# A change to a kernel

A Trainium2 kernel in raw Bass. Each change is traced through the code before it is run; then its result is given, and at the end why.

## The inputs

From the reference program:

~~~python
D_MODEL = 1024
BATCH = 1
SEQ = 1024
DEPTH = 1
CHUNK = 64
EPS = 1e-6
D_MIX = D_MODEL
CONV_K = 4
SSD_HEADS = 8
SSD_HEAD_DIM = 64
SSD_DIM = SSD_HEADS * SSD_HEAD_DIM
SSD_GROUPS = 2
SSD_STATE = 128
SSD_CONV_DIM = SSD_DIM + 2 * SSD_GROUPS * SSD_STATE
ATT_HEADS = 4
ATT_KV_HEADS = 2
ATT_HEAD_DIM = 64
ATT_DIM = ATT_HEADS * ATT_HEAD_DIM
ATT_KV_DIM = ATT_KV_HEADS * ATT_HEAD_DIM
WINDOW = 128
WIN_CHUNKS = WINDOW // CHUNK
GDN_HEADS = 4
GDN_HEAD_K = 64
GDN_HEAD_V = 64
GDN_KDIM = GDN_HEADS * GDN_HEAD_K
GDN_DIM = GDN_HEADS * GDN_HEAD_V
GDN_CONV_DIM = 2 * GDN_KDIM + GDN_DIM
FF = ((8 * D_MODEL // 3 + 255) // 256) * 256
IN_SIZES = (ATT_DIM, ATT_KV_DIM, ATT_KV_DIM,
            SSD_DIM, SSD_CONV_DIM, SSD_HEADS,
            GDN_CONV_DIM, GDN_DIM, GDN_HEADS, GDN_HEADS)
IN_COLS = sum(IN_SIZES)
GRID_W = 64
HEAD_DIM = 64
N_Q_HEADS = 8
N_KV_HEADS = 2
GQA_GROUP = N_Q_HEADS // N_KV_HEADS
ATTN_WIDTH = N_Q_HEADS * HEAD_DIM
Q_BLOCK = 128
CHUNK_2 = 128
def setup_inputs(seed=0):
    out = dict(first_inputs(seed))
    for name, value in second_inputs(seed + 1).items():
        if name != "x":
            out[name + "_2"] = value
    return out
def setup_inputs(seed=0):
    import zlib
    import numpy as np
    out = dict(_drawn_inputs(seed))
    spreads = {}
    factors = {'attn_sinks': 64.0,
     'ssd_conv_b': 5.304,
     'gdn_dt_bias': 33.688,
     'gdn_norm_w': 3.557,
     'norm_gain_2': 3.81,
     'q_gain_2': 8.0,
     'k_gain_2': 8.0,
     'ln_v_gain_2': 8.0,
     'ln_v_bias_2': 33.575,
     'b_spatial_2': 8.0,
     'b_merge_2': 8.0,
     'gdn_A_log': 8.0}
    for name, (base, spread) in spreads.items():
        noise = np.random.default_rng([zlib.crc32(name.encode()), seed]).standard_normal(out[name].shape)
        drawn = base * np.exp(spread * noise) if base else spread * noise
        out[name] = __import__('jax').numpy.asarray(drawn.astype(out[name].dtype))
    for name, factor in factors.items():
        out[name] = (out[name] * factor).astype(out[name].dtype)
    return out
~~~

## The kernel

This version passes the check below. Parts that the changes do not touch are left out, as marked.

~~~python
from contextlib import ExitStack
from itertools import islice
import numpy as np
import concourse.bass as bass
from concourse import mybir
F32 = mybir.dt.float32
F32R = mybir.dt.float32r
BF16 = mybir.dt.bfloat16
I32 = mybir.dt.int32
ALU = mybir.AluOpType
ACT = mybir.ActivationFunctionType
AX = mybir.AxisListType.X
P = 128
T = 1024
NT = T // P
D = 1024
KD = D // P
# ... lines 18 to 27 left out
    ident = np.eye(P)
    upper = (i[:, None] <= i[None, :]).astype(float)
# ... lines 30 to 40 left out
    inv = (10000.0 ** (-np.arange(0, 32, 2, dtype=np.float32) / 32)).astype(np.float32)
# ... lines 42 to 44 left out
    st = np.stack([-sin, sin], 2).reshape(T, 64)
    two = [np.tile(m, (1, 2)).reshape(NT, P, 2 * 64).transpose(1, 0, 2).reshape(P, NT * P) for m in (ct, st)]
    return np.ascontiguousarray(c1), np.ascontiguousarray(np.concatenate(two, 1).astype(np.float32))
C_ID, C_UP, C_BLK, C_B32, C_LV, C_NEG, C_ALI = 0, 128, 256, 384, 512, 768, 896
C_END = C_ALI + 4 * 256
# ... lines 50 to 53 left out
        for s, kind in enumerate(kinds):
# ... lines 55 to 84 left out
    for _, _, _, _, parts, _ in DOWN:
# ... lines 86 to 93 left out
    for kind, j in [("v2", 0), ("ga", 0)] + [("vi", j) for j in range(4)] + [("ga", 1), ("u2", 0), ("u2", 1)]:
        second(kind, j)
    for kind, j in MERGED:
# ... lines 97 to 103 left out
NORMED = (3, 6, 7)
MERGED = [("u2", 2), ("gb", 0), ("gb", 2), ("ga", 2)] + [(kind, j) for j in (6, 4, 2, 0) for kind in ("sga", "sgb")]
# ... lines 106 to 109 left out
MUL = (0, 3, 1, 2, 4, 6, 5)
# ... lines 111 to 136 left out
def schedule(units):
# ... lines 138 to 142 left out
    def run(kinds, after=lambda kd: []):
        for kd in kinds:
            if kd not in begun:
                s.append(("unit", by[kd]))
            s.extend([x for d, x in late if d <= 0])
            late[:] = [(d - 1, x) for d, x in late if d > 0] + list(after(kd))
# ... lines 149 to 162 left out
    steps = iter(range(31))
    s += [("sa", 0), ("as", 0), ("sg", 0), ("sa", 1), ("yo", 0)]
    for c in range(NT):
# ... lines 166 to 172 stand in the diff
    assert next(steps, None) is None
    def at(kind, c, lv=None):
        return [(kind, c if lv is None else (c, lv))] if 0 <= c < NT else []
# ... lines 176 to 182 stand in the diff
    s += tk("wo", (0, 0, 1), (0, 1, 1), (0, 2, 0), (0, 2, 1), (0, 3, 0), (0, 3, 1))
# ... lines 184 to 215 left out
    for m in range(pairs):
# ... lines 217 to 219 left out
        s += [("a2v", (m, 3))] + exps(2 * m + 5) + scores(2 * m + 6)
# ... lines 221 to 234 stand in the diff
    for j in range(0, 8, 2):
        run([("ya", j), ("ya", j + 1)])
# ... lines 237 to 247 left out
def products_of(item):
    kind, a = item
    made = {"sa": ["bc0", "bc1"], "rk": ["kT", "qT"], "rj": ["kq0", "kq1"]}
    if kind in made:
# ... lines 252 to 255 left out
        return ["x", "t"] if a[1] == 5 else ["t"]
# ... lines 257 to 263 stand in the diff
    unit_of = {u["kind"]: n for n, u in enumerate(units)}
# ... lines 265 to 270 left out
    for it in sched:
        for key in products_of(it):
# ... lines 273 to 275 left out
    for it in sched:
        kind, j = it
# ... lines 278 to 308 left out
        before = sorted({bank_last[b] for b in range(b0, b0 + width) if b in bank_last})
# ... lines 310 to 316 left out
    for x, it in enumerate(sched):
        kind, j = it
        if kind in ("unit", "half"):
# ... lines 320 to 330 left out
    for it in sched:
        kind, j = it
        if kind in ("unit", "half", "tk"):
# ... lines 334 to 355 left out
        jobs.append(dict(key=key, slot=s0, user=user, freed=[jobs[x]["user"] for x in freed]))
# ... lines 357 to 369 left out
    for it in sched:
# ... lines 371 to 375 left out
        key = jobs[n]["key"]
        return "dve" if isinstance(key, tuple) and key[0] == "dm" and key[1] in (1, 2, 6) else "pool"
    def weight_op(n):
        key = jobs[n]["key"]
        return DOWN[key[1]][3] if key[0] == "dm" else (ADD, ADD, None, None, ADD, SUB, SUB)[MUL[key[1]]]
    def sum_maker(n):
        key = jobs[n]["key"]
# ... lines 383 to 387 left out
        key, who = jobs[n]["key"], sum_maker(n)
# ... lines 389 to 402 left out
    for it in sched:
# ... lines 404 to 415 left out
    x_blocks = nc.dram_tensor("x_blocks", [2, P, 1024], F32).ap()
    ctx = ExitStack()
    with ctx:
        def sem(name):
            return ctx.enter_context(nc.semaphore(name))
        def sbuf(name, shape, kb, dt=F32):
            return nc.alloc_sbuf_tensor_at(name, [P] + list(shape), dt, offset=SBUF_BASE + int(kb * 1024), align_bytes=8)
        hT = [sbuf("h_hi", [KD, T], 0, F32R), sbuf("h_lo", [KD, T], 32, F32R)]
# ... lines 424 to 428 left out
        con = sbuf("con", [C_END], 96)
        ident = con[:, C_ID:C_ID + P]
        upper = con[:, C_UP:C_UP + P]
# ... lines 432 to 441 left out
        ss = sbuf("ss", [NT], 106.75)
        rs = sbuf("rs", [NT], 106.8125)
        nv = sbuf("nv", [64], 106.875)
        nt_ = sbuf("nt_", [64], 107.125)
        mean = sbuf("mean", [NT], 107.375)
# ... lines 447 to 454 left out
        BC = sbuf("BC", [4, T], 108)
        xs = sbuf("xs", [NT, 512], 124)
        Bt = sbuf("Bt", [NT, 256], 140)
        qkv = sbuf("qkv", [NT, 768], 148)
# ... lines 459 to 461 left out
        da = sbuf("da", [NT, 12], 193.5)
        nacs = sbuf("nacs", [NT, 12], 193.875)
        eacs = sbuf("eacs", [NT, 12], 194.25)
# ... lines 465 to 484 left out
        cd = sbuf("cd", [NT, 12], 220.75)
# ... lines 486 to 491 left out
        Eg = [sbuf(f"Eg{i}", [4, P], 48 + 2 * i) for i in range(2)]
# ... lines 493 to 498 stand in the diff
        Sst = sbuf("Sst", [512], 60)
# ... lines 500 to 504 left out
        uw = [sbuf(f"uw{i}", [512], 48 + 2 * i) for i in range(2)]
# ... lines 506 to 524 left out
        sg = [sbuf(f"sg{i}", [T], 204 + 4 * i) for i in range(2)]
        m1, m4, m3, ca = (sbuf(x, [512], 97 + 2 * i) for i, x in enumerate(("m1", "m4", "m3", "ca")))
        cb, cf = sbuf("cb", [512], 212), sbuf("cf", [512], 214)
        wsum = [sbuf(f"wsum{i}", [512], (216, 218, 210)[i]) for i in range(3)]
        bsum = [m1, m4, m3, ca]
# ... lines 530 to 534 left out
        aoT = sbuf("aoT", [4, T], 108)
# ... lines 536 to 548 left out
        PT = [[sbuf(f"PT{i}_{k}", [512], 196 + 4 * i + 2 * k, F32R) for k in range(2)] for i in range(4)]
        ot = sbuf("ot", [512], 212)
# ... lines 551 to 556 stand in the diff
        vm = vv[:].rearrange("p c (i n) -> p c i n", i=4)
        uT = sbuf("uT", [4, T], 188)
        gaT0 = sbuf("gaT0", [T], 218.75)
        gaT1 = sbuf("gaT1", [T], 212)
        wsr = sbuf("wsr", [8, P], 196)
        lnp = sbuf("lnp", [2, 512], 200)
        wsT = sbuf("wsT", [8, P], 204)
        bsp = sbuf("bsp", [4, P], 208)
        lsq = sbuf("lsq", [512], 220)
# ... lines 566 to 576 left out
        con_loaded, rest_loaded, small_loaded = sem("con_loaded"), sem("rest_loaded"), sem("small_loaded")
        x_loaded = [sem(f"x_loaded{i}") for i in range(NT)]
        raw_loaded = [sem(f"raw_loaded{i}") for i in range(4)]
        w_split = sem("w_split")
        pool_hi = sem("pool_hi")
        gemm_done = [sem(f"gemm_done{i}") for i in range(4)]
        gemm_read = [sem(f"gemm_read{i}") for i in range(4)]
        side_done = [sem(f"side_done{i}") for i in range(4)]
# ... lines 585 to 601 stand in the diff
        sig_in = [sem(f"sig_in{i}") for i in range(len(RELOADS))]
        x1_out, x1_in = sem("x1_out"), [sem(f"x1_in{i}") for i in range(2)]
        res_loaded, gain_loaded, rope_loaded, ln_loaded, x2_in, out_stored = (
            sem(x) for x in ("res_loaded", "gain_loaded", "rope_loaded", "ln_loaded", "x2_in",
# ... lines 606 to 609 left out
        def unit_done(eng, n):
            kd = units[n]["kind"] if not isinstance(n, tuple) else (None,)
            if isinstance(n, tuple) and n[0] == "dm":
                _, i, x = n
# ... lines 614 to 659 left out
        def gemm_product(eng, n):
            eng.wait_ge(gemm_done[gemm_use[n][1]], gemm_use[n][2])
        def gemm_consumed(eng, n):
            eng.wait_ge(gemm_read[gemm_use[n][1]], gemm_use[n][2])
# ... lines 664 to 714 left out
        def pair_of(kd, k):
            b11, b12, b21, b22 = ((k + 4 * i, slice(512 * t, 512 * t + 512)) for i in range(2) for t in range(2))
            return [(b11, b22, ALU.add), (b21, b11, ALU.subtract), (b12, b22, ALU.subtract), (b21, b22, ALU.add), (b12, b11, ALU.add)][kd]
# ... lines 718 to 761 left out
        def side_product(eng, key):
            p = prod[key]
            eng.wait_ge(side_done[p % 4], p // 4 + 1)
            return S[p % 4]
        def side_consumed(eng, key):
            p = prod[key]
            eng.wait_ge(side_read[p % 4], p // 4 + 1)
# ... lines 769 to 776 left out
            def frees(self, ins, key):
                p = prod[key]
                ins.then_inc(side_read[p % 4], 1)
                self.eng.wait_ge(side_read[p % 4], p // 4 + 1)
# ... lines 781 to 791 left out
        def hslice(c):
            return slice(c * P, (c + 1) * P)
        def widen(ap, n):
            return ap.unsqueeze(2).to_broadcast([P, ap.shape[1], n])
        def h64(x):
            return x.rearrange("p (h d) -> p h d", d=64)
        def four(b):
            return b[:].rearrange("p (h n) -> p h n", h=4)
# ... lines 800 to 802 left out
        def over(ap, m):
            return ap.unsqueeze(1).to_broadcast([P, m, ap.shape[1]])
# ... lines 805 to 841 left out
        def _(sp):
# ... lines 843 to 886 left out
            sp.dma_start(bias16[:, 12:16], bcast(a["gdn_dt_bias"], 4)).then_inc(small_loaded, 16)
            sp.dma_start(alog[:, 0:8], bcast(a["ssd_A_log"], 8)).then_inc(small_loaded, 16)
            sp.dma_start(alog[:, 8:12], bcast(a["gdn_A_log"], 4)).then_inc(small_loaded, 16)
            sp.dma_start(dskip[:], bcast(a["ssd_D"], 8)).then_inc(small_loaded, 16)
            s = a["attn_sinks"]
            for p in range(2):
                sp.dma_start(sinkb[:, 2 * p:2 * p + 2], bass.AP(s.tensor, s.offset + p, [[0, P], [2, 2]]), allow_slow_non_contiguous=True).then_inc(small_loaded, 16)
            sp.dma_start(con[:, P:], a["con1"][:, P:]).then_inc(rest_loaded, 16)
            for w in range(2, len(ws)):
                if w == rec_weight:
                    load_z(0)
                    load_z(1)
                    for c in range(NT):
                        side_consumed(sp, (("rj", c), "kq1"))
                        for b in range(4):
                            r = slice(32 * b, 32 * b + 32)
                            sp.dma_start(a_blocks[c, :, b].rearrange("h j i -> j h i"), SQ[c][r, :, 0, r]).then_inc(a_out, 16)
                    sp.wait_ge(a_out, 16 * 4 * NT)
                    sp.dma_start(AB[:], a_blocks.rearrange("c h b j i -> (c h b) j i")).then_inc(a_in, 16)
                    for c in range(2, NT):
                        load_z(c)
                    sp.wait_ge(N["inv_done"], 1)
# ... lines 909 to 919 stand in the diff
                    part = int(w == down0 + 12)
                    if part == 0:
                        sp.wait_ge(f_out, 16 * len(spilled))
                    gemm_product(sp, (last_up, 6 if part else 4))
                    for key, n in sorted(spilled.items(), key=lambda x: x[1]):
                        if n // 8 == part:
                            sp.dma_start(f_at[key][:], f_dram[n]).then_inc(f_in[part], 16)
                load_weights(w)
            sp.wait_ge(out_stored, 16 * NT)
        @block.gpsimd
        def _(pool):
            step = Steps(pool, N["pool_step"])
            gp = nc.gpsimd
            begun = set()
            split_hi = [0]
            def split(n):
# ... lines 936 to 950 left out
                gp.tensor_scalar(hi[:], raw[key % 4][:], 1.0, 0.0, ALU.mult, ALU.add).then_inc(pool_hi, 1)
                split_hi[0] += 1
                pool.wait_ge(pool_hi, split_hi[0])
                gp.tensor_tensor(lo[:], raw[key % 4][:], hi[:], ALU.subtract).then_inc(w_split, 1)
# ... lines 955 to 957 left out
            for it in sched:
# ... lines 959 to 967 left out
                elif kind == "dsq" and j != (1, 1):
                    t, h = j
                    pool.wait_ge(gain_loaded, 32)
                    for pair in range(2):
                        pool.wait_ge(N["sq_part"], 16 + 8 * t + 4 * h + 2 * pair + 2)
# ... lines 973 to 993 stand in the diff
                        side_consumed(pool, (it, k))
                        step(gp.tensor_tensor(hT[1][:, k, t], hfull[:, k, t], hT[0][:, k, t], ALU.subtract), "low_ready")
                elif kind == "pa":
                    c, z = j, j % 2
                    if c == 0:
                        pool.wait_ge(N["init_done"], 1)
                        pool.wait_ge(N["eacs_ready"], 1)
                        for q in range(14):
# ... lines 1002 to 1007 stand in the diff
                    step(gp.tensor_tensor(h64(kb[z][:]), h64(qkv[:, c, 256:512]), widen(beta[:, c, :], 64), ALU.mult), "rec_kb")
# ... lines 1009 to 1042 left out
        def _(pe):
            mm, tr = nc.tensor.matmul, nc.tensor.transpose
            def bank(key):
                p = prod[key]
                if p >= 4:
                    pe.wait_ge(side_read[p % 4], p // 4)
                return S[p % 4]
            def done(last, key):
                last.then_inc(side_done[prod[key] % 4], 1)
# ... lines 1052 to 1135 left out
            def mul(j):
# ... lines 1137 to 1141 left out
                for k in range(4):
                    if j[0] == unit_of["gate", 2] and MUL[j[1]] not in (1, 4):
                        pe.wait_ge(N["comb_lo"], {3: 1, 0: 5, 2: 9, 6: 13, 5: 17}[MUL[j[1]]] + k)
                    if j[0] == first_merged and MUL[j[1]] in (0, 3, 2):
                        pe.wait_ge(N["c2_lo"], {0: 1, 3: 5, 2: 9}[MUL[j[1]]] + k)
                    if j[0] == first_merged and MUL[j[1]] in (6, 5):
                        pe.wait_ge(N["c3_lo"], {6: 1, 5: 5}[MUL[j[1]]] + k)
                    b = mul_operand(j[1], k, units[j[0]]["kind"] in MERGED)
                    mm(o, hi[:, k, :], b[0], start=k == 0, stop=False)
                    mm(o, hi[:, k, :], b[1], start=False, stop=False)
                    last = mm(o, lo[:, k, :], b[0], start=False, stop=k == 3)
# ... lines 1153 to 1159 left out
            for it in sched:
# ... lines 1161 to 1192 left out
                elif kind == "mx":
# ... lines 1194 to 1196 left out
                    for k in range(KD):
                        b = bank((it, k))
                        for i in range(4):
                            c = 4 * j + i
                            src = atts[:, c, hslice(k)] if k < 2 else xs[:, c, hslice(k - 2)] if k < 6 else qkv[:, c, hslice(k - 6)]
                            last = tr(b[:, hslice(i)], src, ident)
                        done(last, (it, k))
                elif kind == "smT":
                    gemm_consumed(pe, unit_of["sm", 0])
                    b = bank((it, 0))
                    src = stage_of(("sm", 0))[1]
# ... lines 1208 to 1210 left out
                elif kind == "acs":
# ... lines 1212 to 1218 stand in the diff
                    if kind == "convT":
                        pe.wait_ge(N["conv_act"], j + 1)
                        if j in (4, 5):
                            src = BC[:, j - 4, :]
# ... lines 1223 to 1262 left out
                elif kind in ("pa", "sa"):
                    c = j
                    for key in products_of(it):
                        b = bank((it, key))
                        i = 2 if kind == "pa" else int(key[-1])
                        if kind == "pa" and c == 0:
# ... lines 1269 to 1274 stand in the diff
                        done(last, (it, key))
# ... lines 1276 to 1367 left out
                elif kind == "q2B":
                    pe.wait_ge(N["rope_done"], (j + 1) % 5 + 1)
                    for n in range(4):
                        b = bank((it, n))
                        for i in range(4):
                            last = tr(b[:, hslice(i)], rpd[:, 4 * (n % 2) + i, n // 2].rearrange("p a d -> p (a d)"), ident)
# ... lines 1374 to 1380 stand in the diff
                        for s in range(4):
# ... lines 1382 to 1439 left out
        def _(act):
# ... lines 1441 to 1451 left out
            def squares(row, scratch, tiles, ready=lambda c: None):
                for c in tiles:
                    ready(c)
                    ins = af(scratch, row(c), ACT.Square, accum_out=ss[:, c:c + 1])
                    step(ins, "ss_ready" if c == tiles[-1] else None)
# ... lines 1457 to 1532 left out
            def mul(j):
                n, i = j
                kind, before = units[n]["kind"][0], mul_before[0]
                def final(i):
# ... lines 1537 to 1553 left out
                    else:
                        x = units[n]["kind"][1] // 2, m, int(t.start > 0)
                        if x in spilled:
                            act.wait_ge(N["f_made"], count)
                            act.dma_start(f_dram[spilled[x]], sg[m][:, t]).then_inc(f_out, 16)
                if i in (0, 1, 3):
                    if before is not None:
                        gemm_consumed(act, (before, 4 if i == 3 else 2))
                    else:
# ... lines 1563 to 1569 stand in the diff
                        step.frees_gemm(af(dst, gemm_bank(j), ACT.Copy), j)
                    else:
# ... lines 1572 to 1583 left out
            for it in sched:
# ... lines 1585 to 1661 left out
                elif kind == "smT":
                    act.wait_ge(small_loaded, 16 * 7)
                    step(af(easm[:], alog[:], ACT.Exp))
                    act.wait_ge(N["sm_abs"], 1)
                    step(af(sm[2][:], sm[1][:], ACT.Exp, scale=-1.0), "sm_exp")
                elif kind == "acs":
# ... lines 1668 to 1674 stand in the diff
                    tokens_copied(it, 0)
# ... lines 1676 to 1682 left out
                elif kind == "as":
                    act.wait_ge(N["att_max"], j + 1)
                    g = gemm_bank(it)
                    for i in range(4):
                        ins = af(asb[:, i, :], g[:, 256 * i:256 * i + 256], ACT.Exp, bias=anm[:, i:i + 1], scale=0.125, accum_out=asum[:, i:i + 1])
# ... lines 1688 to 1699 left out
                elif kind == "pa":
                    c, z = j, j % 2
                    if c == 0:
                        act.wait_ge(N["init_done"], 1)
# ... lines 1704 to 1712 stand in the diff
                    if c >= 2:
                        side_product(act, (("yd", c - 2), 0))
# ... lines 1715 to 1722 stand in the diff
                    act.wait_ge(N["gated"], c + 1)
# ... lines 1724 to 1732 left out
                elif kind == "r2":
                    act.wait_ge(N["o_summed"], j + 1)
                    for h in range(4):
                        step(af(gsq[:], qkv[:, j, 64 * h:64 * h + 64], ACT.Square, accum_out=nss_g[:, j, h:h + 1]), "sq_gdn" if h == 3 else None)
# ... lines 1737 to 1744 stand in the diff
                        x = qkv[:, c, P * i:P * i + P].rearrange("p (h n) -> p h n", h=4)
# ... lines 1746 to 1760 left out
                elif kind == "load":
                    if j == 0:
                        for k in range(4, 8):
                            side_consumed(act, (("mx", 1), k))
                        src = a["post_mix_norm"]
# ... lines 1766 to 1793 left out
                    elif j == 3:
# ... lines 1795 to 1800 left out
                        for i, name in enumerate(("ln_v_gain_2", "ln_v_bias_2")):
                            src = a[name]
                            act.dma_start(lnp[:, i, :], bass.AP(src.tensor, src.offset, [[0, P], [1, 512]])).then_inc(ln_loaded, 16)
                    elif j == 4:
# ... lines 1805 to 1808 left out
                        src = a["final_gain_2"]
                        act.dma_start(fgb[:], bass.AP(src.tensor, src.offset, [[0, P], [1, D]])).then_inc(x2_in, 16)
# ... lines 1811 to 1824 left out
                elif kind == "ln":
# ... lines 1826 to 1832 stand in the diff
                        side_product(act, (("a2x", (j // 2 - 2, 3)), 0))
                    g = scores_product(act, j)
                    step.frees_scores(af(Pb[j % 4][:], g[:], ACT.Exp, bias=a2m[:, 2 + j % 2:3 + j % 2], scale=0.125,
                                         accum_out=a2d[:, j % 8:j % 8 + 1]), j)
# ... lines 1837 to 1850 left out
                elif kind == "split4":
                    if j == 0:
                        gemm_product(act, (last_merged, 0))
                        act.wait_ge(N["ga_gated"], 6)
# ... lines 1855 to 1859 left out
                elif kind == "splity":
# ... lines 1861 to 1863 left out
                    step(af(hT[0][:, j, :], yt[j % 4][:], ACT.Copy), "yT_hi")
# ... lines 1865 to 1878 stand in the diff
                    if j == 0:
# ... lines 1880 to 1898 left out
        def _(dve):
# ... lines 1900 to 1903 left out
            def sums_ready():
                ss_count[0] += 1
                dve.wait_ge(N["ss_ready"], ss_count[0])
# ... lines 1907 to 1916 left out
            def low(dst, b, hi, key=None, gain=None):
                hi_count[0] += 1
                dve.wait_ge(N["hi_ready"], hi_count[0])
                if gain is None:
                    ins = v.tensor_tensor(dst, b, hi, ALU.subtract)
                else:
                    ins = v.scalar_tensor_tensor(out=dst, in0=b, scalar=gain, in1=hi, op0=ALU.mult, op1=ALU.subtract)
                step.frees(ins, key)
# ... lines 1925 to 1928 left out
            def residual(r, c):
                src, dst = (mo, acc)[r][:, c, :], norm_row(r + 1, c)
# ... lines 1931 to 1937 left out
            def unit(n):
# ... lines 1939 to 1948 left out
                elif kind == "up":
                    gemm_consumed(dve, unit_of["gate", j])
# ... lines 1951 to 1959 stand in the diff
                    if j >= 4:
# ... lines 1961 to 1974 left out
                step(v.tensor_tensor(dst, dst, merged_place(n, i), ALU.mult), "ga_gated" if kind == "ga" else "gb_used")
# ... lines 1976 to 1981 left out
                step(v.tensor_tensor(x, x, vm[:, 4 * t:4 * t + 4, q, :], ALU.mult), "vm_used")
# ... lines 1983 to 2108 left out
            for it in sched:
# ... lines 2110 to 2205 left out
                elif kind == "smT":
                    x, t1, e, s, s2, p = (t[:] for t in sm)
# ... lines 2208 to 2211 left out
                    step(v.tensor_tensor(t1, t1, x, ALU.max), "sm_abs")
                    dve.wait_ge(N["sm_exp"], 1)
# ... lines 2214 to 2225 left out
                    step(v.tensor_tensor(da[:, :, 0:8], dts[:, :, 0:8], over(easm[:, 0:8], NT), ALU.mult))
# ... lines 2227 to 2233 stand in the diff
                        dve.wait_ge(z_out[1], 16 * j)
                    step.frees(v.tensor_copy(tok_dest(it, 1), b[:].rearrange("p (c n) -> p c n", c=4)), (it, 1))
                    if kind == "q2T":
# ... lines 2237 to 2239 left out
                        sn = swapped(rope[:, 1])
# ... lines 2241 to 2292 left out
                elif kind == "ao":
                    b = side_product(dve, (it, 0))
                    for p in range(2):
                        o = atts[:, j, :].rearrange("p (k q d) -> p q k d", k=2, q=2)[:, p]
                        s = b[:, 0:256].rearrange("p (k q d) -> p q k d", k=2, q=2)[:, p]
                        ins = v.tensor_tensor(o, s, widen(aden[:, 2 * p:2 * p + 2], 64), ALU.mult)
# ... lines 2299 to 2302 left out
                elif kind == "pa":
                    if j == 0:
# ... lines 2305 to 2308 left out
                        step(v.memset(Sbd[:], 0.0))
# ... lines 2310 to 2315 stand in the diff
                elif kind == "rk":
# ... lines 2317 to 2343 left out
                        step(v.tensor_copy(AB[:], Xb.rearrange("p i n -> p n i")), "inv_done")
# ... lines 2345 to 2425 left out
                elif kind == "ln":
                    b = side_product(dve, (it, 1))
                    step.frees(v.tensor_copy(wsT[:, 4:8], b[:].rearrange("p (i n) -> p i n", i=4)), (it, 1))
# ... lines 2429 to 2443 stand in the diff
                    step(v.reduce_max(mx, g[:], axis=AX))
# ... lines 2445 to 2457 left out
                elif kind == "a2t":
                    b = side_product(dve, (it, 0))
                    step.frees(v.tensor_copy(aoT[:, :, hslice(j)], b[:].rearrange("p (i n) -> p i n", i=4)), (it, 0))
# ... lines 2461 to 2488 stand in the diff
                elif kind == "split4":
# ... lines 2490 to 2520 left out
~~~

## The check

Each version is built for the chip and then run in the instruction-level simulator with its race detector on. The run must end, and the outputs must be finite and agree with the reference within bounds. A version can fail by a data race, a semaphore race, a deadlock, NaN or inf, wrong values, a read of memory that it has not written, or a refusal by the build. The simulator fills memory that was never written with NaN and refuses most reads of bytes that still belong to an earlier tile.

## Change 1, to the kernel above

~~~diff
--- before.py
+++ after.py
@@ -166,7 +166,7 @@
         more = c + 1 < NT
         if more:
             s += [("yd", c), ("ap", c), ("st", c), ("sg", c + 1), ("as", c + 1), ("ao", c), ("yo", c + 1)]
-            s += [("sa", c + 2)] * (c + 2 < NT) + [("inv", n) for n in islice(steps, (0, 6, 6, 6, 6, 7, 0)[c])] + [("sn", 0)] * (c == 3)
+            s += [("sa", c + 2)] * (c + 2 < NT) + [("inv", n) for n in islice(steps, (5, 5, 5, 5, 5, 6, 0)[c])]
         else:
             s += [("gi", 0), ("gx", 0), ("yd", c), ("ap", c), ("ly", (0, 5)), ("gx", 1), ("st", c), ("lx", (0, 5)), ("ao", c)]
             s += [("ly", (0, 6)), ("ly", (1, 5)), ("lx", (0, 6)), ("lx", (1, 5)), ("uw", 0), ("gx", 2)]
@@ -176,7 +176,7 @@
     for c in range(NT):
         s += at("gx", c + 3) + at("ly", c + 1, 6) + at("r1", c) + at("ly", c + 2, 5) + at("lx", c + 1, 6) + at("r2", c)
         s += at("lx", c + 2, 5) + at("uw", c + 1)
-        s += [("gn", n) for n in range(len(NORMED) - 1) if NORMED[n] == c] + [("sn", 1)] * (c == 1)
+        s += [("gn", n) for n in range(len(NORMED) - 1) if NORMED[n] == c] + [("sn", c)] * (c < 2)
     def tk(name, *parts):
         return [("tk", (name,) + x) for x in parts]
     s += [("mx", 0)] + tk("wo", (0, 0, 0), (0, 1, 0)) + [("gn", len(NORMED) - 1), ("mx", 1), ("load", 0)]
@@ -221,14 +221,17 @@
         s += [("a2t", m // 4 - 1)] * (m % 4 == 0 and m > 0) + [("a2o", m)]
     s += [("a2t", NT - 1), ("load", 3)]
     for j in range(4):
+        s += [("c2", n) for n in range(3 * j, 3 * j + 3)]
         run([("vi", j)], lambda kd: [(0, ("viT", kd[1]))])
-        s += [("c2", j)] * (j < 3)
-    run([("ga", 1)], lambda kd: [(0, ("ln", 0))])
+    run([("ga", 1)])
+    s.append(("ln", 0))
     run([("u2", 0), ("u2", 1)])
-    s += [("sp", 0), ("sp", 1), ("c3", 0), ("sp", 2), ("sp", 3), ("sp", 4), ("c3", 1), ("sp", 5), ("sp", 6), ("sp", 7)]
     for kd in MERGED:
         for i in range(7):
             s += [("mul", (by[kd], i))]
+            if kd == MERGED[0]:
+                s += [("c3", n) for n in {0: (0, 1, 2, 3), 1: (4, 5, 6, 7)}.get(i, ())]
+                s += [("sp", n) for n in {2: (0, 1), 3: (2, 3), 4: (4, 5, 6, 7)}.get(i, ())]
             if kd == MERGED[-1]:
                 s += [("split4", 0)] * (i == 2) + [("split4", 1)] * (i == 4)
     s.append(("sig", 0))
@@ -257,7 +260,7 @@
     if kind == "dm":
         return list(range(4)) if a[0] in SIDE and a[1] == 0 else []
     return list(range({"cols": 1, "norm": 8, "mx": 8, "smT": 1, "acs": 1, "convT": 2, "zT": 2, "avT": 2, "q2T": 2, "q2B": 4, "v2T": 2, "viT": 2, "ln": 2, "a2x": 1, "a2v": 0 if kind != "a2v" or a[1] else 1, "a2o": 1,
-                       "a2t": 1, "sp": 1, "ly": 1, "uw": 1, "pa": 1, "sg": 1, "yo": 1, "yd": 1, "st": 1, "r1": 1, "r2": 1,
+                       "a2t": 1, "sp": 1, "c3": 1, "ly": 1, "uw": 1, "pa": 1, "sg": 1, "yo": 1, "yd": 1, "st": 1, "r1": 1, "r2": 1,
                        "ap": 2, "ao": 1}.get(kind, 0)))
 def build_program(nc, a, out):
     ws, units = weight_units()
@@ -493,6 +496,7 @@
         kTp = [sbuf(f"kTp{i}", [4, P], 52 + 2 * i) for i in range(2)]
         kk = [sbuf(f"kk{i}", [2, P], 56 + i) for i in range(2)]
         kb = [sbuf(f"kb{i}", [256], 58 + i) for i in range(2)]
+        md = [sbuf(f"md{i}", [4, P], 40 + 4 * i) for i in range(2)]
         E = [sbuf(f"E{i}", [8, P], 40 + 4 * i) for i in range(2)]
         xc = [sbuf(f"xc{i}", [2, 512], 48 + 4 * i) for i in range(2)]
         AB = sbuf("AB", [32, 32], 56)
@@ -551,6 +555,8 @@
         ovt = [sbuf(f"ovt{i}", [256], 214 + i) for i in range(2)]
         cmb2 = [[sbuf(f"cmbs{q}_{i}", [4, 512], 124 + 16 * q + 8 * i, F32R) for i in range(2)] for q in range(3)]
         hF = [x[:].bitcast(F32) for x in hT]
+        csum = [m1, ca]
+        identr = sbuf("identr", [P], 105, F32R)
         vist = [sbuf(f"vist{i}", [T], 188 + 4 * i) for i in range(2)]
         wt = [sbuf("wt0", [512], 210), sbuf("wt1", [512], 220)]
         vv = sbuf("vv", [NT, 512], 172)
@@ -585,17 +591,18 @@
         side_read = [sem(f"side_read{i}") for i in range(4)]
         act_step, dve_step = sem("act_step"), sem("dve_step")
         N = {k: sem(k) for k in (
-            "init_done", "ss_ready", "diag_ready", "hi_ready", "conv_acc", "conv_act", "sm_abs", "sm_exp", "inv_done", "x_exp",
+            "init_done", "md_ready", "ss_ready", "diag_ready", "hi_ready", "conv_acc", "conv_act", "sm_abs", "sm_exp", "inv_done", "x_exp",
             "sm_arg", "beta_ready", "da_ready", "eacs_ready", "prep_done", "att_max", "att_exp", "rec_kb",
             "rec_vn", "rec_S", "mix_ssd", "mix_gdn", "gated", "sq_gdn", "kbv_ready", "resid_done", "d_hi", "d_low", "d_sum", "d_used", "d_copied", "w_sum_v", "rope_done", "gb_used",
             "mean_done", "ln_done", "a2_max", "split_hi", "split_lo", "y_done", "yT_hi", "yT_lo", "final_done",
             "ga_gated", "pt_used", "fold_ready", "tok_sq", "kx_ready", "ed_ready", "o_summed", "sq_ssd",
             "ssd_rs", "gdn_rs", "pool_step", "sq_part", "rs_ready",
-            "c2_w", "c2_s", "c2_hi", "c2_lo", "c3_w", "c3_s", "c3_hi", "c3_lo", "quad_ready", "vm_used",
+            "ln_sq", "c2_w", "c2_s", "c2_hi", "c2_lo", "c3_lo", "idr_ready", "quad_ready", "vm_used",
             "low_ready", "acc_gained", "comb_sum", "comb_add", "comb_hi", "comb_lo", "w_sum", "w_quarter_hi", "t_copied", "sg_ready", "f_made", "tok_used", "ob_sq", "ob_gained")}
         z_out = [sem(f"z_out{i}") for i in range(2)]
         z_in = [sem(f"z_in{i}") for i in range(2)]
-        zg_in, a_out, a_in, x_out, x_in = (sem(x) for x in ("zg_in", "a_out", "a_in", "x_out", "x_in"))
+        zg_in, a_out, a_in, x_out = (sem(x) for x in ("zg_in", "a_out", "a_in", "x_out"))
+        x_in = [sem(f"x_in{c}") for c in range(NT)]
         f_out, f_in = sem("f_out"), [sem(f"f_in{i}") for i in range(2)]
         x2_out = [sem(f"x2_out{i}") for i in range(2)]
         sig_out = [sem(f"sig_out{i}") for i in range(STORED)]
@@ -909,11 +916,11 @@
                     sp.dma_start(x_blocks[0], Xb.rearrange("p i n -> p (i n)")).then_inc(x_out, 16)
                     sp.dma_start(x_blocks[1], AB[:].rearrange("p i n -> p (i n)")).then_inc(x_out, 16)
                     sp.wait_ge(x_out, 32)
-                    for i in range(2):
-                        src = x_blocks[i].rearrange("(g b) (i n) -> (b i) g n", b=4, i=32)
-                        dst = qkv[:, :, P * i:P * i + P].rearrange("p c (h n) -> p c h n", h=4)
-                        for c in range(NT):
-                            sp.dma_start(dst[:, c], src[:, 4 * c:4 * c + 4, :]).then_inc(x_in, 16)
+                    for c in range(NT):
+                        for i in range(2):
+                            src = x_blocks[i].rearrange("(g b) (i n) -> (b i) g n", b=4, i=32)
+                            dst = qkv[:, :, P * i:P * i + P].rearrange("p c (h n) -> p c h n", h=4)
+                            sp.dma_start(dst[:, c], src[:, 4 * c:4 * c + 4, :]).then_inc(x_in[c], 16)
                     side_consumed(sp, (("ao", NT - 1), 0))
                     sp.dma_start(zg[:], z_dram[:, 512:768].rearrange("(c p) n -> p c n", p=P)).then_inc(zg_in, 16)
                 if w in (down0 + 5, down0 + 12):
@@ -973,21 +980,13 @@
                         x = acc[:, 4 * t + 2 * pair:4 * t + 2 * pair + 2, 512 * h:512 * h + 512]
                         step(gp.tensor_tensor(x, x, over(gbc2[:, 512 * h:512 * h + 512], 2), ALU.mult), "acc_gained")
                 elif kind == "c2":
+                    (r1, t1), (r2, t2), op = pair_of(j // 4, j % 4)
                     if j == 0:
                         side_consumed(pool, (("a2t", NT - 1), 0))
                         pool.wait_ge(N["ga_gated"], 1)
-                    for k in range(4):
-                        (r1, t1), (r2, t2), op = pair_of(j, k)
-                        if 4 * j + k >= 2:
-                            pool.wait_ge(N["c2_s"], 4 * j + k - 1)
-                        step(gp.tensor_tensor(wt[k % 2][:], hF[1][:, r1, t1], hF[1][:, r2, t2], op), "c2_w")
-                elif kind == "c3":
-                    gemm_product(pool, unit_of["u2", 1])
-                    for k in range(4):
-                        (r1, t1), (r2, t2), op = pair_of(3 + j, k)
-                        if 4 * j + k >= 2:
-                            pool.wait_ge(N["c3_s"], 4 * j + k - 1)
-                        step(gp.tensor_tensor(wt[k % 2][:], hF[1][:, r1, t1], hF[1][:, r2, t2], op), "c3_w")
+                    if j >= 2:
+                        pool.wait_ge(N["c2_s"], j - 1)
+                    step(gp.tensor_tensor(wt[j % 2][:], hF[1][:, r1, t1], hF[1][:, r2, t2], op), "c2_w")
                 elif kind == "norm" and j[0] == 1:
                     t = slice(512 * j[1], 512 * j[1] + 512)
                     for k in range(KD):
@@ -1002,6 +1001,10 @@
                             if q not in (6, 7):
                                 for h in range(2):
                                     side_consumed(pool, (("convT", q), h))
+                    if c >= 2:
+                        side_product(pool, (("pa", c - 2), 0))
+                    step(gp.tensor_tensor(md[z][:], over(upper, 4), widen(da[:, c, 8:12], P), ALU.mult), "md_ready")
+                    if c == 0:
                         step(gp.tensor_tensor(bge[:], beta[:], eacs[:, :, 8:12], ALU.mult))
                     if c >= 2:
                         side_product(pool, (("rk", c - 2), "kT"))
@@ -1212,7 +1215,8 @@
                     pe.wait_ge(N["da_ready"], 1)
                     pe.wait_ge(rest_loaded, 16)
                     b = bank((it, 0))
-                    done(mm(b[:, 0:96], upper, da[:].rearrange("p c h -> p (c h)"), start=True, stop=True), (it, 0))
+                    mm(b[:, 0:96], upper, da[:].rearrange("p c h -> p (c h)"), start=True, stop=True)
+                    done(mm(b[:, 96:192], upper[:, P - 1:P].to_broadcast([P, P]), da[:].rearrange("p c h -> p (c h)"), start=True, stop=True), (it, 0))
                 elif kind in ("convT", "zT", "avT", "v2T", "viT", "q2T"):
                     kd = {"convT": "conv", "zT": "z", "avT": "av", "v2T": "v2", "viT": "vi", "q2T": "q2"}[kind], j
                     src = stage_of(kd)[1]
@@ -1269,6 +1273,10 @@
                             pe.wait_ge(N["da_ready"], 1)
                             pe.wait_ge(N["init_done"], 1)
                         mm(b[:].rearrange("p (h n) -> p h n", h=4), identb[:], over(negb[:], 4), start=True, stop=False)
+                        if kind == "pa":
+                            pe.wait_ge(N["md_ready"], c + 1)
+                            done(mm(b[:], con[:, C_NEG:C_NEG + P], md[c % 2][:].rearrange("p h n -> p (h n)"), start=False, stop=True), (it, key))
+                            continue
                         for h in range(4):
                             last = mm(b[:, hslice(h)], da[:, c, 4 * i + h:4 * i + h + 1].to_broadcast([P, P]), upper,
                                       start=False, stop=h == 3)
@@ -1374,7 +1382,15 @@
                         done(last, (it, n))
                 elif kind == "ln":
                     pe.wait_ge(ln_loaded, 16 * 5)
+                    pe.wait_ge(N["idr_ready"], 1)
                     transposed(it, lambda h: [wsr[:, 4 * h + i, :] for i in range(4)])
+                elif kind == "c3":
+                    b = bank((it, 0))
+                    (r1, t1), (r2, t2), _ = pair_of(3 + j // 4, j % 4)
+                    for i in range(2):
+                        mm(b[:], identr[:], hT[i][:, r1, t1], start=i == 0, stop=False)
+                        last = mm(b[:], identr[:], hT[i][:, r2, t2], start=False, stop=i == 1)
+                    done(last, (it, 0))
                 elif kind == "a2s":
                     c, h = j // 8, j % 8
                     if j == 0:
@@ -1563,7 +1579,6 @@
                         act.wait_ge(N["comb_lo"], 12)
                     if n == first_merged:
                         act.wait_ge(N["c2_lo"], 12)
-                        act.wait_ge(N["c3_lo"], 8)
                     gemm_product(act, j)
                     dst = {0: m1, 1: m4, 3: m3}[i][:]
                     if i == 0:
@@ -1668,7 +1683,8 @@
                     act.wait_ge(N["sm_arg"], 1)
                     step(af(beta[:], sm[3][:, :, 8:12], ACT.Exp), "beta_ready")
                     side_consumed(act, (it, 0))
-                    step(af(eacs[:], nacs[:], ACT.Exp, scale=-1.0), "eacs_ready")
+                    step(af(eacs[:], nacs[:], ACT.Exp, scale=-1.0))
+                    step(af(cd[:], cd[:], ACT.Exp), "eacs_ready")
                 elif kind in tok_items:
                     if kind == "q2T" and j < 4:
                         act.wait_ge(N["rope_done"], j + 1)
@@ -1704,9 +1720,7 @@
                     if c >= 2:
                         side_consumed(act, (("rj", c - 2), "kq1"))
                     b = side_product(act, (it, 0))
-                    for h in range(4):
-                        step(af(Eg[z][:, h, :], b[:, hslice(h)], ACT.Exp, bias=nacs[:, c, 8 + h:9 + h]))
-                    step.frees(af(cd[:, c, 8:12], four(b)[:, :, P - 1], ACT.Exp), (it, 0))
+                    step.frees(af(Eg[z][:], four(b), ACT.Exp), (it, 0))
                     step(af(ed[:, c, 8:12], Eg[z][:, :, P - 1], ACT.Copy), "ed_ready")
                 elif kind == "sa":
                     c, z = j, j % 2
@@ -1715,8 +1729,11 @@
                     for i in range(2):
                         b = side_product(act, (it, f"bc{i}"))
                         for h in range(4):
-                            step(af(E[z][:, 4 * i + h, :], b[:, hslice(h)], ACT.Exp, bias=nacs[:, c, 4 * i + h:4 * i + h + 1]))
-                        step.frees(af(cd[:, c, 4 * i:4 * i + 4], four(b)[:, :, P - 1], ACT.Exp), (it, f"bc{i}"))
+                            ins = af(E[z][:, 4 * i + h, :], b[:, hslice(h)], ACT.Exp, bias=nacs[:, c, 4 * i + h:4 * i + h + 1])
+                            if h < 3:
+                                step(ins)
+                            else:
+                                step.frees(ins, (it, f"bc{i}"))
                     step(af(ed[:, c, 0:8], E[z][:, :, P - 1], ACT.Copy), "ed_ready")
                 elif kind == "st":
                     c, z = j, j % 2
@@ -1737,8 +1754,8 @@
                 elif kind == "gx":
                     c, z = j, j % 3
                     if c == 0:
-                        act.wait_ge(x_in, 16 * 2 * NT)
                         gemm_product(act, ("as", NT - 1))
+                    act.wait_ge(x_in[c], 32)
                     if c >= 3:
                         side_product(act, (("uw", c - 3), 0))
                     for i, d in enumerate((X, XT)):
@@ -1826,7 +1843,8 @@
                     b = side_product(act, (it, 0))
                     step.frees(af(wsT[:, 0:4], b[:].rearrange("p (i n) -> p i n", i=4), ACT.Copy), (it, 0))
                     act.wait_ge(N["mean_done"], 1)
-                    squares(lambda c: vv[:, c, :], lsq[:], range(NT))
+                    for c in range(NT):
+                        step(af(lsq[:], vv[:, c, :], ACT.Square, bias=mean[:, c:c + 1], accum_out=ss[:, c:c + 1]), "ln_sq")
                 elif kind == "a2e":
                     act.wait_ge(N["a2_max"], j + 1)
                     if j >= 4:
@@ -1865,14 +1883,12 @@
                 elif kind == "c2":
                     if j == 0:
                         side_consumed(act, (("a2t", NT - 1), 0))
-                    for k in range(4):
-                        act.wait_ge(N["c2_s"], 4 * j + k + 1)
-                        step(af(cmb2[j][0][:, k, :], bsum[k][:], ACT.Copy), "c2_hi")
+                    act.wait_ge(N["c2_s"], j + 1)
+                    step(af(cmb2[j // 4][0][:, j % 4, :], csum[j % 2][:], ACT.Copy), "c2_hi")
                 elif kind == "c3":
-                    for k in range(4):
-                        (r1, t1), _, _ = pair_of(3 + j, k)
-                        act.wait_ge(N["c3_s"], 4 * j + k + 1)
-                        step(af(hT[1][:, r1, t1], bsum[k][:], ACT.Copy), "c3_hi")
+                    (r1, t1), _, _ = pair_of(3 + j // 4, j % 4)
+                    b = side_product(act, (it, 0))
+                    step(af(hT[1][:, r1, t1], b[:], ACT.Copy), "hi_ready")
                 elif kind == "sig":
                     k, j0, q = RELOADS[j]
                     y = stored_at(k, j0)
@@ -1951,9 +1967,6 @@
                     gemm_product(dve, n)
                     dve.wait_ge(x1_out, 32)
                     step.frees_gemm(v.tensor_tensor(f0[:, j, :], sg[j][:], g[:], ALU.mult), n)
-                elif kind == "ga" and j == 1:
-                    gemm_consumed(dve, n)
-                    step(v.tensor_tensor(aoT[:, 1, :], aoT[:, 1, :], gaT1[:], ALU.mult), "ga_gated")
                 elif kind == "ya":
                     sig_ready(dve, "sga", j)
                     gemm_product(dve, n)
@@ -2227,7 +2240,8 @@
                     step(v.tensor_tensor(da[:, :, 8:12], dts[:, :, 12:16], over(easm[:, 8:12], NT), ALU.mult), "da_ready")
                 elif kind == "acs":
                     b = side_product(dve, (it, 0))
-                    step.frees(v.tensor_scalar(nacs[:].rearrange("p c h -> p (c h)"), b[:, 0:96], -1.0, None, ALU.mult), (it, 0))
+                    step(v.tensor_scalar(nacs[:].rearrange("p c h -> p (c h)"), b[:, 0:96], -1.0, None, ALU.mult))
+                    step.frees(v.tensor_copy(cd[:].rearrange("p c h -> p (c h)"), b[:, 96:192]), (it, 0))
                 elif kind in tok_items:
                     b = side_product(dve, (it, 1))
                     if kind == "zT" and j > 0:
@@ -2310,6 +2324,7 @@
                         dve.wait_ge(rest_loaded, 16)
                         step(v.tensor_copy(identb[:], ident))
                         step(v.tensor_copy(negb[:], con[:, C_NEG:C_NEG + P]))
+                        step(v.tensor_scalar(con[:, C_NEG:C_NEG + P], upper, -1.0, 1.0, ALU.mult, ALU.add))
                         step(v.tensor_scalar(alib[:].rearrange("p i n -> p (i n)"), con[:, C_ALI:C_END], 8.0, None, ALU.mult))
                         step(v.memset(hidden[:], NEG))
                         step(v.memset(Sst[:], 0.0), "init_done")
@@ -2429,15 +2444,17 @@
                     for q in range(4):
                         side_consumed(dve, (("viT", q), 0))
                     step(v.reduce_sum(mean[:], vv[:], axis=AX))
-                    step(v.tensor_scalar(mean[:], mean[:], -1.0 / 512, None, ALU.mult))
+                    step(v.tensor_scalar(mean[:], mean[:], -1.0 / 512, None, ALU.mult), "mean_done")
                     for c in range(NT):
-                        step(v.tensor_scalar(vv[:, c, :], vv[:, c, :], mean[:, c:c + 1], None, ALU.add), "mean_done" if c == NT - 1 else None)
-                    sums_ready()
+                        dve.wait_ge(N["ln_sq"], c + 1)
+                        step(v.scalar_tensor_tensor(out=vv[:, c, :], in0=vv[:, c, :], scalar=mean[:, c:c + 1], in1=lnp[:, 0, :],
+                                                    op0=ALU.add, op1=ALU.mult))
                     rsqrt(rs[:], ss[:], 1.0 / 512)
                     for c in range(NT):
-                        step(v.scalar_tensor_tensor(out=vv[:, c, :], in0=vv[:, c, :], scalar=rs[:, c:c + 1], in1=lnp[:, 0, :],
-                                                    op0=ALU.mult, op1=ALU.mult))
-                        step(v.tensor_tensor(vv[:, c, :], vv[:, c, :], lnp[:, 1, :], ALU.add), "ln_done" if c == NT - 1 else None)
+                        step(v.scalar_tensor_tensor(out=vv[:, c, :], in0=vv[:, c, :], scalar=rs[:, c:c + 1], in1=lnp[:, 1, :],
+                                                    op0=ALU.mult, op1=ALU.add), "ln_done" if c == NT - 1 else None)
+                    gemm_consumed(dve, unit_of["ga", 1])
+                    step(v.tensor_tensor(aoT[:, 1, :], aoT[:, 1, :], gaT1[:], ALU.mult), "ga_gated")
                 elif kind == "a2s":
                     g = scores_product(dve, j)
                     mx, neg = a2m[:, j % 2:j % 2 + 1], a2m[:, 2 + j % 2:3 + j % 2]
@@ -2461,28 +2478,20 @@
                 elif kind == "load" and j == 3:
                     gemm_consumed(dve, unit_of["ga", 0])
                     step(v.tensor_tensor(aoT[:, 0, :], aoT[:, 0, :], gaT0[:], ALU.mult), "ga_gated")
+                    step(v.tensor_copy(identr[:], ident), "idr_ready")
                 elif kind == "c2":
-                    for k in range(5):
-                        if k < 4:
-                            (r1, t1), (r2, t2), op = pair_of(j, k)
-                            step(v.tensor_tensor(bsum[k][:], hF[0][:, r1, t1], hF[0][:, r2, t2], op))
-                            dve.wait_ge(N["c2_w"], 4 * j + k + 1)
-                            step(v.tensor_tensor(bsum[k][:], bsum[k][:], wt[k % 2][:], ALU.add), "c2_s")
-                        if k > 0:
-                            dve.wait_ge(N["c2_hi"], 4 * j + k)
-                            step(v.tensor_tensor(cmb2[j][1][:, k - 1, :], bsum[k - 1][:], cmb2[j][0][:, k - 1, :], ALU.subtract), "c2_lo")
+                    (r1, t1), (r2, t2), op = pair_of(j // 4, j % 4)
+                    step(v.tensor_tensor(csum[j % 2][:], hF[0][:, r1, t1], hF[0][:, r2, t2], op))
+                    dve.wait_ge(N["c2_w"], j + 1)
+                    step(v.tensor_tensor(csum[j % 2][:], csum[j % 2][:], wt[j % 2][:], ALU.add), "c2_s")
+                    for n in range(max(j - 1, 0), j + (j == 11)):
+                        dve.wait_ge(N["c2_hi"], n + 1)
+                        x, y = (z[:, n % 4, :] for z in cmb2[n // 4])
+                        step(v.tensor_tensor(y, csum[n % 2][:], x, ALU.subtract), "c2_lo")
                 elif kind == "c3":
-                    gemm_product(dve, unit_of["u2", 1])
-                    for k in range(5):
-                        if k < 4:
-                            (r1, t1), (r2, t2), op = pair_of(3 + j, k)
-                            step(v.tensor_tensor(bsum[k][:], hF[0][:, r1, t1], hF[0][:, r2, t2], op))
-                            dve.wait_ge(N["c3_w"], 4 * j + k + 1)
-                            step(v.tensor_tensor(bsum[k][:], bsum[k][:], wt[k % 2][:], ALU.add), "c3_s")
-                        if k > 0:
-                            (r1, t1), _, _ = pair_of(3 + j, k - 1)
-                            dve.wait_ge(N["c3_hi"], 4 * j + k)
-                            step(v.tensor_tensor(hT[0][:, r1, t1], bsum[k - 1][:], hT[1][:, r1, t1], ALU.subtract), "c3_lo")
+                    (r1, t1), _, _ = pair_of(3 + j // 4, j % 4)
+                    b = side_product(dve, (it, 0))
+                    low(hT[0][:, r1, t1], b[:], hT[1][:, r1, t1], (it, 0))
                 elif kind == "sp":
                     b = side_product(dve, (it, 0))
                     step.frees(v.tensor_tensor(vm[:, j], b[:].rearrange("p (i n) -> p i n", i=4), bsp[:], ALU.add), (it, 0))
~~~

### Trace

1. Hunks in order.
- Schedule: `inv` steps become (5,5,5,5,5,6,0); `sn` 0 moves into the later loop; `c2` becomes 12 items placed before the `vi` units; `ln` follows `ga` 1; `c3` becomes 8 items inside `MERGED[0]`, four after mul 0 and four after mul 1, with `sp` after muls 2 to 4.
- `products_of`: `c3` gains one side product.
- Buffers: `md` at 40 and 44 KiB, `csum = [m1, ca]`, `identr` at 105 KiB.
- Semaphores: `md_ready`, `ln_sq`, `idr_ready` and eight `x_in`; `c3_w`, `c3_s`, `c3_hi` go, `c3_lo` stays in the list.
- SP: the X reload runs chunk by chunk. Pool: `c2` per item, its `c3` gone, `md` made in `pa`.
- PE: a second `acs` matmul, the `pa` mask matmul, and `c3` as identity matmuls.
- ACT: `cd` early, `pa` in one exp, `sa` frees on its last exp, per-chunk `x_in`, `ln` squares with bias, `c2`/`c3` reworked, one `c3_lo` wait removed.
- DVE: the `ga` 1 gate moves into `ln`; `acs`, `ln`, `c2`, `c3` are rewritten; `con[:, C_NEG:...]` is overwritten.

2. `inv`: 5·5+6 = 31, so `assert next(steps, None) is None` holds. Starting at c=0 needs AB loaded; SP loads it after the `rj` products are consumed. The `inv` and `sn` bodies are left out, so nothing is claimed about them.

3. Is the `pa` algebra right? `tensor_scalar(con[:, C_NEG:...], upper, -1.0, 1.0, ALU.mult, ALU.add)` gives 1 where k > m. `md` holds da[k] where k <= n. The product sums da over m < k <= n, which is acs[n] − acs[m], the value the old bias produced. `negb` is copied from the old mask one DVE step earlier, and PE waits `init_done` before c=0. The values agree.

4. `md` ordering: c=0 writes slot 0 and raises `md_ready` to 1, which PE awaits; c=2 reuses slot 0 after `side_product(pool, (("pa", c - 2), 0))`, so the reader is done; c=7 uses slot 1 after pa 5. `md` lies under E (40 to 48 KiB). ACT writes E only after an `sa` product, whose matmul follows every `pa` matmul on PE, and the Trainium skill's tensor engine page says matmuls complete in program order. No overlap in time remains.

5. `acs`: columns 0:96 and 96:192 share a bank, each with start. The second clears bits, not data, and nothing accumulates later, so columns 0:96 survive (the skill's PSUM page). `upper[:, P-1:P]` is all ones, giving chunk totals. DVE copies them to `cd`, ACT exponentiates after `side_consumed`, and `eacs_ready` follows. What else lay at 220.75 KiB is left out.

6. `x_in[c]` receives two DMAs of 16 and the wait is 32, so it passes only when both have landed. `gx` c reads only chunk c of `qkv`. Sound.

7. `c2` trips. j=0: DVE writes csum[0], waits `c2_w` 1, adds, `c2_s` becomes 1; `range(0, 0)` is empty. j=1: csum[1], then n=0 waits `c2_hi` 1 and writes the low part. j=2: csum[0] is rewritten, after its low part was taken in j=1. j=11: n = 10 and 11, so `c2_lo` reaches 12. Pool's wt slot at j waits `c2_s` j−1, which is the sum of j−2. PE's waits 1, 5, 9 plus k are all met.

8. `ln`: (v + mean)·gain, then times rs plus bias, equals the old form. DVE overwrites vv[:, c] after `ln_sq` c+1, so ACT has read it. `lsq` and wt[1] share 220 KiB; ACT writes `lsq` after `mean_done`, which DVE raises after every `c2` sum has consumed wt. Ordered.

9. `c3` values: items 0 to 3 use pair 3 (b21 + b22), items 4 to 7 pair 4 (b12 + b11), both sums. Four identity matmuls add hi and lo parts with start only on the first. ACT writes `hT[1][:, r1, t1]` after the product, hence after the `u2` matmuls and this item's reads. `identr` is ready through `idr_ready` in `ln`. The data path holds.

10. `c3` signalling: who now raises `c3_lo`? ACT's wait on it was removed, but PE's stays, since the printed lines in PE's `mul` are not in the diff:
`if j[0] == first_merged and MUL[j[1]] in (6, 5):`
`pe.wait_ge(N["c3_lo"], {6: 1, 5: 5}[MUL[j[1]]] + k)`
The old increment was the deleted DVE step ending `"c3_lo")`. The replacement is `low(hT[0][:, r1, t1], b[:], hT[1][:, r1, t1], (it, 0))`. Inside `low`, the end is `step.frees(ins, key)`, and `frees` does `ins.then_inc(side_read[p % 4], 1)`. It is given no semaphore name. ACT's `c3` raises `hi_ready`; Pool has no `c3` branch now. No printed increment of `c3_lo` remains.

11. Could a left-out line raise it? The body of `low` is printed through its `frees`; the four omitted lines after it belong to code the change does not touch. In the passing version `c3_lo` was raised exactly eight times by the removed step, matching waits 1 to 8, so an extra hidden source is not indicated.

12. When is it met? MUL = (0, 3, 1, 2, 4, 6, 5). Muls i = 0 to 4 take 0, 3, 1, 2, 4 and pass. At i=5, MUL is 6, k=0: PE waits `c3_lo` >= 1 while the value is 0. PE's queue stops there, so the following merged muls never run, ACT and DVE wait for their products, and SP waits for `out_stored`. The run cannot end.

13. Remaining: `hi_ready` is counted in order on DVE for `c3`, and `frees` returns the bank once per product. The `ga` 1 gate waits `gemm_consumed`. Seven net new semaphores; the total cannot be formed.

14. Weighing: the lost `c3_lo` increment is certain on every schedule. The possible aliases at 105 KiB and 220.75 KiB rest on unseen lines and carry no verdict. The forecast is a hang, with PE stuck at the sixth product of the first merged unit.

Verdict before the run: it deadlocks (chance of passing: 5 in 100).

### Result

The version deadlocked.

~~~text
DeadlockException: Deadlock detected!
simulate(): machine quiescent with 31 timeline(s) still parked — deadlock:
  core 0 I-13018: parked on SemWait { wait: SyncWait { sync_type: semaphore, id: 197, ant_name: Some("c3_lo"), wait_mode: sem_ge_imm, wait_value: Some(1), wait_reg: None }, receive_overhead_ns: 29 }
  core 0 I-19370: parked on SemWait { wait: SyncWait { sync_type: semaphore, id: 119, ant_name: Some("gemm_done2"), wait_mode: sem_ge_imm, wait_value: Some(29), wait_reg: None }, receive_overhead_ns: 4 }
  core 0 I-25177: parked on SemWait { wait: SyncWait { sync_type: semaphore, id: 119, ant_name: Some("gemm_done2"), wait_mode: sem_ge_imm, wait_value: Some(29), wait_reg: None }, receive_overhead_ns: 7 }
  core 0 I-2679: parked on SemWait { wait: SyncWait { sync_type: semaphore, id: 2
~~~

## Trying a fix

Steps 10 and 12 found this fault. I-13018 is parked on `c3_lo` >= 1, the first `c3_lo` wait of product 6 in PE's `mul`; `low` raises only `side_read`. The two lines on `gemm_done2` >= 29 fit engines waiting for this same product, and the message is cut after them.

~~~diff
--- before.py
+++ after.py
@@ -1149,5 +1149,5 @@
                         pe.wait_ge(N["c2_lo"], {0: 1, 3: 5, 2: 9}[MUL[j[1]]] + k)
                     if j[0] == first_merged and MUL[j[1]] in (6, 5):
-                        pe.wait_ge(N["c3_lo"], {6: 1, 5: 5}[MUL[j[1]]] + k)
+                        side_consumed(pe, (("c3", {6: 0, 5: 4}[MUL[j[1]]] + k), 0))
                     b = mul_operand(j[1], k, units[j[0]]["kind"] in MERGED)
                     mm(o, hi[:, k, :], b[0], start=k == 0, stop=False)
~~~

Product 6 now waits for `c3` items 0 to 3 and product 5 for items 4 to 7. Each `side_read` increment comes from the subtraction in `low`, which follows `hi_ready`, so both parts are written. A later user of the bank waits for that increment first, so the count stays ordered. No semaphore or space is added. Faults hidden so far may show: the late `sp` items against an earlier use of `vm`, or values after the merged units. Chance of passing: 82 in 100.

The patched version passed the check.

The run confirms that the waits on `side_read` let the first merged unit finish; neither fault feared in the forecast, in the `sp` items or in the values, showed. It tells nothing of a chip, where the patched version was not run. The patch cures the fault with the order that the old counts gave and gives up nothing. The name `c3_lo` stays in the list of `N` without a printed use and could be removed there.

## Why change 1 failed

The rule, from the code: a `wait_ge` needs increments that reach its value. Before the change, the removed DVE step supplied 2 × 4 = 8, enough for waits 1 to 8. A chip would likely hang too: the Trainium skill's page on debugging hangs names unsatisfiable semaphore waits as a cause.

The trace in hindsight. The forecast was right, and by the real cause. Steps 10 and 12 decided it: the first matched the surviving PE wait with the deleted increment, the second placed the stop, and both hold in this. Step 12's clause that SP waits for `out_stored` is not borne out by the printed lines: `load_weights(w)` for the remaining weights stands before that wait, so SP may well be held there first, and the body of `load_weights` is left out. Step 11 inferred from the count of eight that no left-out line raises `c3_lo`; the message bears this out. Step 4's claim that each `sa` matmul behind an E write follows every `pa` matmul rests in part on schedule lines left out. The patched version keeps `md`, `identr` and the early `cd` and passed, so the open doubts about 40, 105 and 220.75 KiB are settled for the simulator.

To carry over. When a change replaces the step that raises a named semaphore, look for every wait on that name across all engines, including lines outside the diff, and count the increments that remain against each waited value.
